# A change to a kernel

A Trainium2 kernel in Tile. Each change is traced through the code before it is run; then its result is given, and at the end why.

## The inputs

From the reference program:

~~~python
D_MODEL = 1024
BATCH = 1
SEQ = 512
DEPTH = 2
GRID_W = 64
N_Q_HEADS = 8
N_KV_HEADS = 2
HEAD_DIM = 64
Q_BLOCK = 128
ROPE_THETA = 10000.0
ATTN_WIDTH = N_Q_HEADS * HEAD_DIM
KV_WIDTH = N_KV_HEADS * HEAD_DIM
SGU_GROUPS = 8
SGU_WIDTH = 512
SGU_GROUP_DIM = SGU_WIDTH // SGU_GROUPS
SGU_CHUNK = 128
Q_END = ATTN_WIDTH
K_END = Q_END + KV_WIDTH
V_END = K_END + KV_WIDTH
Z_END = V_END + 2 * SGU_WIDTH
GA_END = Z_END + D_MODEL
IN_COLS = GA_END + D_MODEL
N_EXPERTS = 64
TOP_K = 8
N_GROUPS = 8
TOPK_GROUPS = 4
EXPERT_FF = 256
SHARED_FF = 256
ROUTED_SCALE = 2.5
MOE_BLOCK = 128
ALPHA = (2 * DEPTH) ** 0.25
BETA = (8 * DEPTH) ** -0.25
kernel_name = 'hybrid_gqa_sgu_moe_deepnorm_encoder'
_drawn_inputs = setup_inputs
def setup_inputs(seed: int = 0) -> dict:
    key = jax.random.key(seed)
    ks = jax.random.split(key, 26)
    L, D, E = DEPTH, D_MODEL, N_EXPERTS
    f32 = jnp.float32
    def nrm(k, shape, s):
        return jax.random.normal(k, shape, f32) * s
    def gain(k, shape):
        return 1.0 + 0.02 * jax.random.normal(k, shape, f32)
    w_in = nrm(ks[4], (L, D, IN_COLS), D ** -0.5)
    w_in = w_in.at[:, :, K_END:V_END].multiply(BETA)
    return {
        'x': nrm(ks[0], (BATCH, SEQ, D), 1.0),
        'c': nrm(ks[1], (BATCH, D), 1.0),
        'w_ada': nrm(ks[2], (L, D, 6 * D), 0.5 * D ** -0.5),
        'b_ada': nrm(ks[3], (L, 6 * D), 0.02),
        'w_in': w_in,
        'q_scale': gain(ks[5], (L, HEAD_DIM)),
        'k_scale': gain(ks[6], (L, HEAD_DIM)),
        'sgu_ln_g': gain(ks[7], (L, SGU_WIDTH)),
        'sgu_ln_b': nrm(ks[8], (L, SGU_WIDTH), 0.02),
        'w_spatial': nrm(ks[9], (L, SGU_GROUPS, SGU_CHUNK, SGU_CHUNK), SGU_CHUNK ** -0.5),
        'b_spatial': nrm(ks[10], (L, SGU_GROUPS, SGU_CHUNK), 0.02),
        'w_branch_a': nrm(ks[11], (L, ATTN_WIDTH, D), ATTN_WIDTH ** -0.5),
        'w_branch_b': nrm(ks[12], (L, SGU_WIDTH, D), SGU_WIDTH ** -0.5),
        'w_out': nrm(ks[13], (L, D, D), BETA * D ** -0.5),
        'ln1_g': gain(ks[14], (L, D)),
        'ln1_b': nrm(ks[15], (L, D), 0.02),
        'router_w': nrm(ks[16], (L, D, E), D ** -0.5),
        'router_bias': nrm(ks[17], (L, E), 0.01),
        'w_gate': nrm(ks[18], (L, E, D, EXPERT_FF), D ** -0.5),
        'w_up': nrm(ks[19], (L, E, D, EXPERT_FF), D ** -0.5),
        'w_down': nrm(ks[20], (L, E, EXPERT_FF, D), BETA * EXPERT_FF ** -0.5),
        'ws_gate': nrm(ks[21], (L, D, SHARED_FF), D ** -0.5),
        'ws_up': nrm(ks[22], (L, D, SHARED_FF), D ** -0.5),
        'ws_down': nrm(ks[23], (L, SHARED_FF, D), BETA * SHARED_FF ** -0.5),
        'ln2_g': gain(ks[24], (L, D)),
        'ln2_b': nrm(ks[25], (L, D), 0.02),
    }
def setup_inputs(seed=0):
    import zlib
    import numpy as np
    out = dict(_drawn_inputs(seed))
    spreads = {}
    factors = {'q_scale': 8.0,
     'k_scale': 8.0,
     'sgu_ln_g': 26.99,
     'sgu_ln_b': 31.403,
     'b_spatial': 28.137,
     'w_branch_a': 3.33}
    for name, (base, spread) in spreads.items():
        noise = np.random.default_rng([zlib.crc32(name.encode()), seed]).standard_normal(out[name].shape)
        drawn = base * np.exp(spread * noise) if base else spread * noise
        out[name] = __import__('jax').numpy.asarray(drawn.astype(out[name].dtype))
    for name, factor in factors.items():
        out[name] = (out[name] * factor).astype(out[name].dtype)
    return out
~~~

## The kernel

This version passes the check below. Parts that the changes do not touch are left out, as marked.

~~~python
import math
from contextlib import ExitStack
import numpy as np
import concourse.bass as bass
import concourse.bacc as bacc
import concourse.tile as tile
from concourse import mybir
from concourse.bass import ds, IndirectOffsetOnAxis
from concourse.bass_utils import run_bass_kernel_spmd
F32 = mybir.dt.float32
F32R = mybir.dt.float32r
BF16 = mybir.dt.bfloat16
I32 = mybir.dt.int32
AF = mybir.ActivationFunctionType
OP = mybir.AluOpType
AX = mybir.AxisListType
DEPTH = 2
D = 1024
T = 512
NT = 4
NK = 8
E = 64
NH = 8
TOP = 8
ALPHA = (2 * DEPTH) ** 0.25
BIG = 1.0e30
CAPS = [224, 192] + [160] * 2 + [128] * 8 + [96] * 19 + [64] * 27 + [32] * 6
WD_BUFS = 3
LATE = 2
PRE = 1
FIRSTS = 1
ENDS = 3
MORE = 2
AHEAD = 8
assert len(CAPS) == E
PE_FULL, PE_PART, LOAD, STORE = 14.8, 16.6, 8.7, 1.5
def _units():
# ... lines 38 to 56 left out
    while len(l64) > 1:
        blocks.append([[(l64.pop(), 0, 0, 64), (l64.pop(), 0, 64, 64)]])
    units, cur, at = [], [], 0
    for r in l96 + l64 + l32:
        off = 0
        while off < CAPS[r]:
            n = min(CAPS[r] - off, 128 - at)
            cur.append((r, off, at, n))
            off, at = off + n, at + n
            if at == 128:
                blocks.append([cur])
                cur, at = [], 0
    assert not cur
    def need(block):
        pe = sum(PE_FULL if len(u) == 1 else PE_PART for u in block)
        return LOAD * len({s[0] for u in block for s in u}) + STORE * len(block) - pe
# ... lines 73 to 82 left out
def _width(segs):
    return min((128 if col == 0 and n == 128 else 64 if col % 64 == 0 and n % 64 == 0 else 32) for _, _, col, n in segs)
def _tiles(segs):
    w = _width(segs)
    return [(i, c, w) for i, (_, _, col, n) in enumerate(segs) for c in range(col, col + n, w)]
def _pieces(col, n):
    out = []
    while n:
        w = 128 if col == 0 and n == 128 else 64 if col % 64 == 0 and n >= 64 else 32
        out.append((col, w))
        col += w
        n -= w
    return out
UNITS = _units()
C_ID, C_U, C_IO, C_P, C_T1, C_DUMP, C_KROW, C_KCOL, C_ECOL, C_HALF, C_TRI, C_CAP, C_IOJ = (
    0, 128, 256, 512, 513, 517, 518, 582, 583, 584, 585, 649, 650)
C_COS = 778
C_SIN = C_COS + 128
C_N = C_SIN + 128
# ... lines 102 to 125 left out
    ang = np.concatenate([row[:, None] * inv, col[:, None] * inv], -1).astype(np.float32)
    k[:, C_COS:C_COS + 128] = np.cos(ang).reshape(NT, 128, 32).transpose(1, 0, 2).reshape(128, 128)
    k[:, C_SIN:C_SIN + 128] = np.sin(ang).reshape(NT, 128, 32).transpose(1, 0, 2).reshape(128, 128)
    return k
_W_COLS = [("q", 0, 512), ("kv", 512, 256), ("zv", 1280, 512), ("zu", 768, 512)]
_W_G = [("ga0", 1792, 512), ("gb0", 2816, 512)], [("ga1", 2304, 512), ("gb1", 3328, 512)]
ADDS = (0, 0), (0, 0), (0, 2), (2, 4)
def trunk(tc, A):
    nc = tc.nc
    ctx = ExitStack()
    def pool(name, side="left", bufs=1):
        return tc.alloc_tile_pool(name=name, bufs=bufs, side=side, reuse_waits="tile")
    ctx.enter_context(tc.manual_schedule())
    per = pool("per")
    pp = ctx.enter_context(tc.tile_pool(name="pp", bufs=8, space=bass.MemoryType.PSUM))
    dram = ctx.enter_context(tc.tile_pool(name="dram", bufs=1, space=bass.MemoryType.DRAM))
    def psum(dt=F32):
        return pp.tile([128, 512], dt, tag="b", name="ps")
    act, dve, gp, pe = nc.scalar, nc.vector, nc.gpsimd, nc.tensor
    def acopy(out, in_):
        return act.activation(out, in_, AF.Copy)
    kc = per.tile([128, C_COS], F32, name="kc")
    cb = per.tile([128, 3 * NK], F32, name="cb")
    nc.sync.dma_start(cb, A["cT"])
    nc.sync.dma_start(kc, A["kc"][:, 0:C_COS])
    ident = kc[:, C_ID:C_ID + 128]
    x = per.tile([128, NT, D], F32, name="x")
    cond = per.tile([128, NK], F32, name="cond")
    act.activation(cond, cb[:, 0:NK], AF.Silu)
    lnc = per.tile([128, DEPTH, 4, NK], F32, name="lnc")
    identr = per.tile([128, 128], F32R, name="identr")
    ub = per.tile([128, 256], BF16, name="ub")
    ones = per.tile([128, 128], F32, name="ones")
    dve.memset(ones, 1.0)
    mhalf = per.tile([128, 40], F32, name="mhalf")
    dve.memset(mhalf, -0.5)
    xd = dram.tile([T, D], F32, name="xd")
    ysl = [dram.tile([T * TOP, D], F32, name=f"ysl{l}") for l in range(DEPTH)]
    st_am = [None]
    cols = {}
    rows = {}
    def rsqrt(out, in_, mult, eps, n):
        gp.tensor_scalar(out, in_, float(mult), float(eps), op0=OP.mult, op1=OP.add)
        gp.tensor_tensor(out, out, mhalf[:, :n], op=OP.pow)
    def ada(wtile, l, m, what):
        acc = st_am[0].tile([128, D], F32, tag="acc", name="acc")
        gp.memset(acc, 0.0)
        if "1" in what:
            gp.memset(acc[32:33, :], 1.0)
        gp.dma_start(acc[0:1, :], A["b_ada"][l:l + 1, m * D:(m + 1) * D])
        yield
        for k in range(NK):
            w = wtile([128, D], F32, "wa")
            nc.sync.dma_start(w, A["w_ada"][l, m, k])
            dve.scalar_tensor_tensor(acc, w, cond[:, k:k + 1], acc, op0=OP.mult, op1=OP.add)
            yield
        yield
        if "col" in what:
            t = per.tile([128, NK], F32, tag=f"c{m}", name=f"c{m}")
            for h in range(2):
                ps = psum()
                for j in range(4):
                    pe.transpose(ps[:, j * 128:(j + 1) * 128], acc[:, (h * 4 + j) * 128:(h * 4 + j + 1) * 128], ident)
                dve.tensor_reduce(t[:, h * 4:h * 4 + 4], ps.rearrange("p (j n) -> p j n", j=4), op=OP.add, axis=AX.X)
            cols[l, m] = t
        else:
            t = (st_am[0] if m == 2 else per).tile([128, D], F32, tag=f"r{m}", name=f"r{m}")
            for h in range(2):
                ps = psum()
                pe.matmul(ps, ones, acc[:, h * 512:(h + 1) * 512], start=True, stop=True)
                acopy(t[:, h * 512:(h + 1) * 512], ps)
            rows[l, m] = t
        yield
    KIND = {0: "col", 1: "col1", 2: "row", 3: "col", 4: "col1", 5: "row"}
    def ada_first(am):
        acc = am.tile([128, 2, D], F32, tag="u", name="acc")
        for m in range(2):
            cols[0, m] = per.tile([128, NK], F32, tag=f"c{m}", name=f"c{m}")
        def load(w, k, h):
            nc.sync.dma_start(w, A["w_ada"][0, 0:2, k, :, h * 512:(h + 1) * 512].rearrange("m p n -> p m n"))
        def add(w, k, h):
            a = acc[:, :, h * 512:(h + 1) * 512]
            if k:
                dve.scalar_tensor_tensor(a, w, cond[:, k:k + 1], a, op0=OP.mult, op1=OP.add)
            else:
                dve.tensor_scalar(a, w, cond[:, 0:1], None, op0=OP.mult)
        def total(ps, m, h):
            for j in range(4):
                pe.transpose(ps[:, j * 128:(j + 1) * 128], acc[:, m, h * 512 + j * 128:h * 512 + (j + 1) * 128], ident)
            t = cols[0, m][:, h * 4:h * 4 + 4]
            dve.tensor_reduce(t, ps.rearrange("p (j n) -> p j n", j=4), op=OP.add, axis=AX.X)
            b = cb[:, (m + 1) * NK + h * 4:(m + 1) * NK + h * 4 + 4]
            dve.scalar_tensor_tensor(t, t, float(m), b, op0=OP.add, op1=OP.add)
        return load, add, total
    def folded(name, scale, shift, g, b):
        t = per.tile([128, 2, NK], F32, tag=name, name=name)
        dve.tensor_tensor(t[:, 0], scale, g, op=OP.mult)
        dve.tensor_tensor(t[:, 1], scale, b, op=OP.mult)
        dve.tensor_tensor(t[:, 1], t[:, 1], shift, op=OP.add)
        return t[:, 0], t[:, 1]
    def split(h_out, l_out, src, on_act=True):
        (acopy if on_act else dve.tensor_copy)(h_out, src)
        dve.tensor_sub(l_out, src, h_out.bitcast(F32))
    def mm3(ps, aH, aL, wH, wL, first, last):
        pe.matmul(ps, aH, wH, start=first, stop=False)
        pe.matmul(ps, aH, wL, start=False, stop=False)
        pe.matmul(ps, aL, wH, start=False, stop=last)
    def stats(src, st=None, h=0):
        if st is None:
            st = per.tile([128, 2, 6], F32, tag="bnst", bufs=2, name="bnst")
        dve.bn_stats(st[:, h, :], src)
        return st
    def normalise(out, src, eps, on_act, st=None, both=False):
        first = 0 if st is None else 1
        for h in range(first, len(src)):
            st = stats(src[h], st, h)
        mv = per.tile([128, 4], F32, tag="bnmv", bufs=2, name="bnmv")
        dve.bn_aggr(mv[:, 0:2], st[:, 0:len(src), :])
        rsqrt(mv[:, 2:3], mv[:, 1:2], 1.0, eps, 1)
        if on_act:
            gp.tensor_scalar(mv[:, 3:4], mv[:, 0:1], mv[:, 2:3], -1.0, op0=OP.mult, op1=OP.mult)
        for h, s in enumerate(src):
            o = out[:, h * 512:(h + 1) * 512]
            if on_act and not (both and h):
                act.activation(o, s, AF.Identity, bias=mv[:, 3:4], scale=mv[:, 2:3])
            else:
                dve.tensor_scalar(o, s, mv[:, 0:1], mv[:, 2:3], op0=OP.subtract, op1=OP.mult)
    def drain(gens, n):
        while n and gens:
            try:
                next(gens[0])
                n -= 1
            except StopIteration:
                gens.pop(0)
    def turn_x(ks):
        pss = [psum() for _ in ks]
        for i in range(NT):
            for k, ps in zip(ks, pss):
                pe.transpose(ps[:, i * 128:(i + 1) * 128], x[:, i, k * 128:(k + 1) * 128], ident)
        return pss
    def mixer(l, st):
        am, wtile = st["am"], st["wtile"]
        sc, sh = st["mod"]
        att = pool("att", "right")
        bg_ada, bg_dve = st["bg"], []
        prep = []
        cur = [0]
        NW = A["wA"].shape[1]
        def ensure(n):
            while len(prep) <= min(n, NW - 5):
                w = wtile([128, D], F32, "w")
                nc.sync.dma_start(w, A["wA"][l, len(prep)])
                H = am.tile([128, D], F32R, tag="wH", bufs=3, name="wH")
                L = am.tile([128, D], F32R, tag="wL", bufs=3, name="wL")
                split(H, L, w, l == 0 or len(prep) > 0)
                prep.append((H, L))
        def step(banks, aH, aL, t, kper, N, nk, n_dve=0, alone=False):
            ensure(cur[0] if alone else cur[0] + 2)
            H, L = prep[cur[0]]
            cur[0] += 1
            for i in range(NT):
                for kk in range(kper):
                    k = t * kper + kk
                    s = slice(i * 128, (i + 1) * 128)
                    mm3(banks[i][:, :N], aH(k)[:, s], aL(k)[:, s], H[:, kk * N:(kk + 1) * N],
                        L[:, kk * N:(kk + 1) * N], k == 0, k == nk - 1)
            if alone:
                return
            drain(bg_ada, 2 if l == 0 and cur[0] > 13 else 1)
            drain(bg_dve, n_dve)
            drain(st["slow"], 2)
        def slab(nt, kper, N, aH, aL, n_dve=0, banks=None, begin=0):
            banks = banks or [psum() for _ in range(NT)]
            for t in range(begin, nt):
                step(banks, aH, aL, t, kper, N, nt * kper, n_dve)
            return banks
        ensure(0)
        hH = am.tile([128, NK, T], F32R, tag="hH", name="hH")
        hL = am.tile([128, NK, T], F32R, tag="hL", name="hL")
        h_H = lambda k: hH[:, k]
        h_L = lambda k: hL[:, k]
        def modulated(k, ps):
            hf = att.tile([128, T], F32, tag="p", bufs=4, name="hf")
            act.activation(hf, ps, AF.Identity, bias=sh[:, k:k + 1], scale=sc[:, k:k + 1])
            split(hH[:, k], hL[:, k], hf)
        turned = st["turned"] if l == 0 else turn_x(range(6))
        if l == 0:
            load, add, total = st["ada"]
            ws = [t[:, k] for t in (am.tile([128, 4, 2, 512], F32, tag="oa", name="wa1"),
                                    att.tile([128, 4, 2, 512], F32, tag="T16a", name="wa0")) for k in range(4)]
        for k in range(len(turned)):
            if k == 2:
                ensure(1)
            modulated(k, turned[k])
            if l == 0 and k == 2:
                for a in range(NK):
                    load(ws[a], a, 1)
            if l == 0:
                for a in range(*ADDS[k]):
                    add(ws[a], a, 1)
        if l == 0:
            ps = psum()
            qbanks = [psum() for _ in range(NT)]
            for t in range(2):
                step(qbanks, h_H, h_L, t, 2, 512, NK, alone=True)
            turned += turn_x(range(4, 7))
            for a in range(ADDS[3][1], NK):
                add(ws[a], a, 1)
            ensure(2)
            total(ps, 1, 1)
            total(ps, 0, 1)
            for k in range(4, 7):
                modulated(k, turned[k])
            modulated(7, *turn_x([7]))
        else:
            qbanks = None
            for k, ps in zip((6, 7), turn_x(range(6, NK))):
                modulated(k, ps)
        T16b = att.tile([128, 4096], F32, tag="T16b", name="qn16")
        qn = T16b[:, 0:2048].rearrange("p (i h d) -> p i h d", i=NT, h=NH)
        kn = att.tile([128, NT, 2, 64], F32, name="kn")
        v = att.tile([128, NT, 2, 64], F32, name="v")
        ss = att.tile([128, 40], F32, name="ss")
        ssq = ss[:, 0:32].rearrange("p (i h) -> p i h", i=NT)
        ssk = ss[:, 32:40].rearrange("p (i h) -> p i h", i=NT)
        rs = att.tile([128, 40], F32, name="rs")
        T4 = att.tile([128, 1024], F32, tag="T4", name="t4")
        q_st = att.tile([128, NT, NH, 2, 64], F32R, tag="T16a", name="q_st")
        k_st = att.tile([128, NT * 2, 2, 2, 64], F32R, tag="k_st", name="k_st")
        banks = slab(4, 2, 512, h_H, h_L, banks=qbanks, begin=2 if qbanks else 0)
        for i in range(NT):
            acopy(qn[:, i], banks[i].rearrange("p (h d) -> p h d", h=NH))
            sq = att.tile([128, 512], F32, tag="p", bufs=4, name="sq")
            act.activation(sq, banks[i], AF.Square)
            dve.tensor_reduce(ssq[:, i], sq.rearrange("p (h d) -> p h d", h=NH), op=OP.add, axis=AX.X)
        banks = slab(2, 4, 256, h_H, h_L)
        for i in range(NT):
            acopy(kn[:, i], banks[i][:, 0:128].rearrange("p (h d) -> p h d", h=2))
            acopy(v[:, i], banks[i][:, 128:256].rearrange("p (h d) -> p h d", h=2))
            sq = att.tile([128, 512], F32, tag="p", bufs=4, name="sq")
            act.activation(sq[:, 0:128], banks[i][:, 0:128], AF.Square)
            dve.tensor_reduce(ssk[:, i], sq[:, 0:128].rearrange("p (h d) -> p h d", h=2), op=OP.add, axis=AX.X)
        rsqrt(rs, ss, 1.0 / 64, 1e-6, 40)
        def rope(t, n, r, tab):
            dve.tensor_tensor(t.rearrange("p i h d -> p (i h) d"), t.rearrange("p i h d -> p (i h) d"),
                              r[:, :, None].to_broadcast([128, NT * n, 64]), op=OP.mult)
            yield
            tv = t.rearrange("p i h (d two) -> p i h d two", two=2)
            x0, x1 = tv[:, :, :, :, 0], tv[:, :, :, :, 1]
            m = NT * n * 32
            t1, t2, t3 = (a.rearrange("p (i h d) -> p i h d", i=NT, h=n)
                          for a in (T16b[:, 2048:2048 + m], T16b[:, 3072:3072 + m], T4[:, 0:m]))
            def bc(a):
                return a[:, :, None, :].to_broadcast([128, NT, n, 32])
            C0, S1, S0, C1 = tab
            dve.tensor_tensor(t1, x0, bc(C0), op=OP.mult)
            yield
            dve.tensor_tensor(t2, x1, bc(S1), op=OP.mult)
            yield
            dve.tensor_tensor(t3, x0, bc(S0), op=OP.mult)
            yield
            dve.tensor_sub(x0, t1, t2)
            yield
            dve.tensor_tensor(t1, x1, bc(C1), op=OP.mult)
            yield
            dve.tensor_add(x1, t3, t1)
            yield
        def turn_qk():
            yield from rope(kn, 2, rs[:, 32:40], st["tabk"])
            k2 = kn.rearrange("p i h d -> p (i h) d")[:, :, None, :].to_broadcast([128, NT * 2, 2, 64])
            acopy(k_st[:, :, 0], k2)
            dve.tensor_sub(k_st[:, :, 1], k2, k_st[:, :, 0].bitcast(F32))
            yield
            yield from rope(qn, NH, rs[:, 0:32], st["tabq"])
            for i in range(NT):
                acopy(q_st[:, i, :, 0, :], qn[:, i])
                dve.tensor_sub(q_st[:, i, :, 1, :], qn[:, i], q_st[:, i, :, 0, :].bitcast(F32))
                yield
        bg_dve.append(turn_qk())
        zv = am.tile([128, NT, 512], F32, tag="zv", name="zv")
        u = am.tile([128, NT, 512], F32, tag="u", name="u")
        banks = slab(4, 2, 512, h_H, h_L, 3)
        for i in range(NT):
            act.activation(zv[:, i], banks[i], AF.Gelu)
        banks = slab(4, 2, 512, h_H, h_L, 3)
        for i in range(NT):
            act.activation(u[:, i], banks[i], AF.Gelu)
        drain(bg_dve, 1000)
        kT = att.tile([128, 2, 2, T], F32R, tag="kT", name="kT")
        for kv in range(2):
            for part in range(2):
                ps = psum(F32R)
                for i in range(NT):
                    pe.transpose(ps[:, i * 128:(i + 1) * 128],
                                 k_st[:, i * 2 + kv, part].rearrange("p a d -> p (a d)"), identr)
                (acopy if part else dve.tensor_copy)(kT[:, kv, part], ps.bitcast(F32))
        qT = att.tile([128, NH, T], F32R, tag="T16b", name="qT")
        for h in range(NH):
            ps = psum(F32R)
            for i in range(NT):
                pe.transpose(ps[:, i * 128:(i + 1) * 128], q_st[:, i, h].rearrange("p a d -> p (a d)"), identr)
            (acopy if h % 2 else dve.tensor_copy)(qT[:, h], ps.bitcast(F32))
        oa = am.tile([128, 2, 4, T], F32R, tag="oa", name="oa")
        oaH, oaL = oa[:, 0], oa[:, 1]
        pTbuf = att.tile([128, 2, 2, NT, 256], F32, tag="T16a", name="pT")
        units = [(pr, qh, qt, hh) for pr in range(4) for qh in range(2) for qt in range(2) for hh in range(2)]
        S = {}
        def s0a(n):
            pr, qh, qt, hh = units[n]
            h = 2 * pr + hh
            kv = h // 4
            qs = (qh * 2 + qt) * 128
            ps = psum()
            for part in range(2):
                pe.matmul(ps, qT[:, h, qs:qs + 128], kT[:, kv, part], start=part == 0, stop=part == 1)
            sm = att.tile([128, 4], F32, tag="sm", bufs=4, name="sm")
            dve.tensor_reduce(sm[:, 0:1], ps, op=OP.max, axis=AX.X)
            dve.tensor_scalar(sm[:, 1:2], sm[:, 0:1], -0.125, None, op0=OP.mult)
            p = att.tile([128, T], F32, tag="p", bufs=4, name="p")
            act.activation(p, ps, AF.Exp, bias=sm[:, 1:2], scale=0.125, accum_out=sm[:, 2:3])
            S[n] = (p, sm)
        def s0b(n):
            p, sm = S[n]
            dve.reciprocal(sm[:, 3:4], sm[:, 2:3])
            dg = att.tile([128, 128], F32, tag="dg", bufs=3, name="dg")
            dve.tensor_scalar(dg, ident, sm[:, 3:4], None, op0=OP.mult)
            S[n] = (p, dg)
        def s1(n):
            pr, qh, qt, hh = units[n]
            p, dg = S.pop(n)
            ps = psum()
            for s in range(NT):
                pe.matmul(ps[:, s * 128:(s + 1) * 128], p[:, s * 128:(s + 1) * 128], dg, start=True, stop=True)
            (dve.tensor_copy if n % 4 == 0 else acopy)(
                pTbuf[:, (n // 4) % 2, hh, :, qt * 128:(qt + 1) * 128], ps.rearrange("p (s q) -> p s q", s=NT))
        def s2(n):
            pr, qh = units[n][:2]
            kv = pr // 2
            ps = psum()
            for s in range(NT):
                for hh in range(2):
                    pe.matmul(ps[hh * 64:(hh + 1) * 64, 0:256], v[:, s, kv, :], pTbuf[:, (n // 4) % 2, hh, s, :],
                              start=s == 0, stop=s == NT - 1)
            dst = oaH[:, pr, qh * 256:(qh + 1) * 256]
            acopy(dst, ps[:, 0:256])
            dve.tensor_sub(oaL[:, pr, qh * 256:(qh + 1) * 256], ps[:, 0:256], dst.bitcast(F32))
        n_u = len(units)
        for n in range(n_u + 6):
# ... lines 474 to 481 left out
            if n == n_u - 1:
                ensure(cur[0] + 1)
        wsp = att.tile([128, 8, 128], F32, tag="T4", name="wsp")
        gp.dma_start(wsp, A["w_sT"][l])
        sgr = []
        for nm in ("sgu_ln_g", "sgu_ln_b"):
            t = att.tile([128, 512], F32, tag="p", bufs=4, name="sgr")
            gp.dma_start(t, A[nm][l:l + 1, :].to_broadcast([128, 512]))
            sgr.append(t)
        bs = att.tile([128, 8], F32, name="bs")
        gp.dma_start(bs, A["b_sT"][l])
        wsHL = att.tile([128, 2, 8, 128], F32R, tag="T16b", name="wsHL")
        vHL = att.tile([128, 2, NT, 512], F32R, tag="T16a", name="vHL")
        def norm_v():
            split(wsHL[:, 0], wsHL[:, 1], wsp)
            yield
            for i in range(NT):
                normalise(zv[:, i], [zv[:, i]], 1e-5, False)
                yield
                dve.tensor_tensor(zv[:, i], zv[:, i], sgr[0], op=OP.mult)
                yield
                dve.tensor_tensor(zv[:, i], zv[:, i], sgr[1], op=OP.add)
                yield
                split(vHL[:, 0, i], vHL[:, 1, i], zv[:, i])
                yield
        bg_dve.append(norm_v())
        def gate(tag):
            banks = slab(4, 2, 512, h_H, h_L, 3)
            gt = att.tile([128, NT, 512], F32, tag=tag, name="gate")
            for i in range(NT):
                act.activation(gt[:, i], banks[i], AF.Sigmoid)
            return gt
        def branch(k4, aH, aL, gt, y, hs, add):
            banks = slab(2, 2, 512, aH, aL)
            for i in range(NT):
                if not add:
                    dve.tensor_tensor(y[:, i, hs], banks[i], gt[:, i], op=OP.mult)
                else:
                    dve.tensor_tensor(gt[:, i], banks[i], gt[:, i], op=OP.mult)
                    (gp if i % 2 else dve).tensor_tensor(y[:, i, hs], y[:, i, hs], gt[:, i], op=OP.add)
        ga = gate("kT")
        gb = gate("k_st")
        drain(bg_dve, 1000)
        for g2 in range(4):
            ps = psum()
# ... lines 527 to 537 left out
        y = att.tile([128, NT, D], F32, tag="T16a", name="y")
        branch(4, lambda k: oaH[:, k], lambda k: oaL[:, k], ga, y, slice(0, 512), False)
        ob = att.tile([128, 2, 4, T], F32R, tag="T16b", name="ob")
# ... lines 541 to 547 left out
        def turn_y(k, H, L):
            ps = psum()
            for i in range(NT):
                pe.transpose(ps[:, i * 128:(i + 1) * 128], y[:, i, k * 128:(k + 1) * 128], ident)
            acopy(H[:, k % 4], ps)
            dve.tensor_sub(L[:, k % 4], ps, H[:, k % 4].bitcast(F32))
        ga = gate("kT")
        y0H = am.tile([128, 4, T], F32R, tag="zv", name="y0H")
        y0L = am.tile([128, 4, T], F32R, tag="u", name="y0L")
# ... lines 557 to 561 left out
        y1H = am.tile([128, 4, T], F32R, tag="hH", name="y1H")
        y1L = am.tile([128, 4, T], F32R, tag="hL", name="y1L")
# ... lines 564 to 574 left out
        t = bring.tile([128, 2048], F32, tag="w", bufs=6, name="rw")
# ... lines 576 to 579 left out
        woH = am.tile([128, NK, 512], F32R, tag="oa", name="woH")
        woL = bring.tile([128, NK, 512], F32R, tag="L16", name="woL")
        for t in range(4):
            w = wtile([128, D], F32, "w")
            nc.sync.dma_start(w, A["wA"][l, NW - 4 + t])
            split(woH[:, 2 * t:2 * t + 2], woL[:, 2 * t:2 * t + 2], w.rearrange("p (k n) -> p k n", k=2))
        drain(bg_ada, 1000)
        gate1 = rows[l, 2]
        def resid(i, ps, hs):
            t = am.tile([128, 512], F32, tag="acc", name="t")
            dve.tensor_tensor(t, ps, gate1[:, hs], op=OP.mult)
            dve.tensor_tensor(x[:, i, hs], x[:, i, hs], t, op=OP.add)
# ... lines 592 to 601 left out
    def moe(l, st):
# ... lines 603 to 605 left out
        hT = bring.tile([128, NK, T], F32, tag="L16", name="hT")
        rw, rb = st["router"]
        ysh = bp.tile([128, NT, D], F32, name="ysh")
        sco = bp.tile([128, NT, E], F32, name="sco")
# ... lines 610 to 612 left out
        eid = bp.tile([1, E], I32, name="eid")
        more = []
        def wnew(part):
            if part == 2:
                return bp.tile([128, 2048], F32, tag="wd", bufs=WD_BUFS, name="wd")
            if more:
                more[0] += 1
                if more[0] % (6 + MORE) >= 6:
                    return more[1].tile([128, 2048], F32, tag="w2", bufs=MORE, name="we")
            return bring.tile([128, 2048], F32, tag="w", bufs=6, name="we")
        def load(which, part):
            t = wnew(part)
            if which == "shared":
                src = A["w_sh"][l, part]
            else:
                if which not in regs:
                    regs[which] = nc.sync.value_load(eid[0:1, which:which + 1], min_val=0, max_val=E - 1)
                src = A["w_exp"][l, ds(regs[which], 1), part].rearrange("o p n -> p (o n)")
            nc.sync.dma_start(t, src)
            return t
        def get(r, part):
            if (r, part) not in weights:
                weights[r, part] = load(r, part)
            return weights[r, part]
        def gate_up(xT, segs, half, ps):
            ws = [get(r, half) for r, _, _, _ in segs]
            for kk in range(4):
                k = half * 4 + kk
                for s, c, m in _tiles(segs):
                    pe.matmul(ps[c:c + m, :], xT[:, k, c:c + m], ws[s][:, kk * 512:(kk + 1) * 512],
                              start=k == 0, stop=k == NK - 1)
        def swiglu(ps, n):
            h1 = bp.tile([128, 256], F32, tag="h1", bufs=2, name="h1")
            act.activation(h1[0:n], ps[0:n, 0:256], AF.Silu)
            h = bp.tile([128, 256], F32, tag="h", bufs=2, name="h")
            dve.tensor_tensor(h[0:n], h1[0:n], ps[0:n, 256:512], op=OP.mult)
            return h
        def turn(h, n):
            ps = psum()
            for j in range(2):
                pe.transpose(ps[:, j * 128:j * 128 + n], h[0:n, j * 128:(j + 1) * 128], ident[0:n, 0:n])
            t = bp.tile([128, 2, 128], F32, tag="hTt", bufs=2, name="hTt")
            acopy(t[:, :, 0:n], ps[:, 0:256].rearrange("p (j t) -> p j t", j=2)[:, :, 0:n])
            return t
        def down(t, segs, n, wcol, y=None):
            if y is None:
                y = bp.tile([128, D], F32, tag="y", bufs=3, name="y")
# ... lines 660 to 673 left out
        SH = [("shared", 0, 0, 128)]
        sh_h = {}
        lnr = bp.tile([128, 2, D], F32, tag="xr", bufs=1, name="lnr")
        gp.dma_start(lnr[:, 0], A["ln1_g"][l:l + 1, :].to_broadcast([128, D]))
        gp.dma_start(lnr[:, 1], A["ln1_b"][l:l + 1, :].to_broadcast([128, D]))
        def shared_up(i, half):
            if half == 0:
                sh_h[i] = psum()
            gate_up(hT[:, :, i * 128:(i + 1) * 128], SH, half, sh_h[i])
            if half:
                sh_h[i] = swiglu(sh_h[i], 128)
        def shared_turn(i):
            sh_h[i] = turn(sh_h[i], 128)
        def shared_down(i):
            down(sh_h[i], SH, 128, None, ysh[:, i])
# ... lines 689 to 701 left out
        scoT = bp.tile([128, T], F32, name="scoT")
# ... lines 703 to 709 left out
        def small(shape, name, dt=F32, tag=None, keep=False):
            return (bp if keep else rt).tile(shape, dt, name=name, tag=tag or name, bufs=1)
# ... lines 712 to 779 left out
        X = small([128, NT, 2, E], "X")
# ... lines 781 to 799 left out
        XT = small([128, NT, 128], "XT")
# ... lines 801 to 804 left out
        above = small([64, E], "above", BF16)
# ... lines 806 to 814 left out
        PW = small([128, NT, E], "PW", keep=True)
        WT = small([128, NT, 196], "WT", F32R, keep=True)
# ... lines 817 to 858 left out
        def rows_of(segs):
            return sum(s[3] for s in segs)
        def onehot(segs, P, base, src):
            for r, off, col, n in segs:
                dve.tensor_tensor(P[:, :, base + col:base + col + n],
                                  kc[:, None, C_IO + off:C_IO + off + n].to_broadcast([128, NT, n]),
                                  src(r).to_broadcast([128, NT, n]), op=OP.is_equal)
# ... lines 866 to 881 left out
        def slots(P, base, segs, rank, row):
# ... lines 883 to 885 left out
            sl = bp.tile([128, 196], F32, tag="sl", bufs=2, name="sl")
            acopy(sl, ps[:, 0:196])
            it = bp.tile([128, 1], I32, tag="it", bufs=4, name="it")
# ... lines 889 to 891 left out
            wc = bp.tile([128, 1], F32, tag="wc", bufs=10, name="wc")
            ii = bp.tile([128, 1], I32, tag="ii", bufs=10, name="ii")
            tk = bp.tile([128, 1], F32, tag="tk", bufs=10, name="tk")
# ... lines 895 to 903 left out
        def scatter(y, ii):
            gp.indirect_dma_start(out=ysl[l], out_offset=IndirectOffsetOnAxis(ap=ii[:, 0:1], axis=0), in_=y,
                                  in_offset=None, bounds_check=T * TOP - 1, oob_is_err=False)
        G = {}
        Pd = {}
        Rd = {}
        def units_of(p):
            return [u_ for u_ in (2 * p, 2 * p + 1) if u_ < n_units]
        def mark_pair(p):
            if not units_of(p):
                return
            P = bp.tile([128, NT, 256], F32R, tag="P", bufs=2, name="P")
            for b_, u_ in enumerate(units_of(p)):
                onehot(UNITS[u_], P, b_ * 128, lambda r: PW[:, :, r:r + 1])
            Pd[p] = P
        def bring_pair(p):
            if not units_of(p):
                return
            P = Pd.pop(p)
            for b_, u_ in enumerate(units_of(p)):
                G[u_] = slots(P, b_ * 128, UNITS[u_], None, rowbuf[:, p % 2 * 2 + b_])
                if u_ >= n_units - LATE:
                    zero = bp.tile([128, D], F32, tag="y", bufs=3, name="zero")
                    gp.memset(zero, 0.0)
                    scatter(zero, G[u_][1])
        def turn_pair(p):
            xg = bp.tile([128, NK, 256], F32, tag="xg", bufs=2, name="xg")
            gather([rowbuf[:, p % 2 * 2 + b_] for b_ in range(len(units_of(p)))], xg)
            for b_, u_ in enumerate(units_of(p)):
                G[u_] = xg[:, :, b_ * 128:(b_ + 1) * 128], *G[u_]
        H = {}
        mark_pair(0)
        rowbuf = bring.tile([128, 4, D], F32, tag="L16", name="rowbuf")
# ... lines 937 to 952 left out
        nov = nc.values_load(ovr[0:1, 128:129], min_val=0, max_val=128)
        cur = small([128, NT], "cur", keep=True)
        off = small([128, 1], "off", keep=True)
        with tc.For_i(0, nov, 1) as j:
            rv = dve.value_load(ovr[0:1, ds(j, 1)], min_val=0, max_val=E - 1)
            rs_ = nc.sync.value_load(ovr[0:1, ds(j, 1)], min_val=0, max_val=E - 1)
            dve.tensor_copy(cur, PW[:, :, ds(rv, 1)].rearrange("p i o -> p (i o)"))
            dve.tensor_copy(off, ovo[:, ds(j, 1)])
            dve.tensor_scalar(cur, cur, off, None, op0=OP.subtract)
            es = nc.sync.value_load(eid[0:1, ds(rs_, 1)], min_val=0, max_val=E - 1)
            for part in range(3):
                t = wnew(2) if part == 2 else ch.tile([128, 2048], F32, tag="w2", bufs=MORE, name="we")
                nc.sync.dma_start(t, A["w_exp"][l, ds(es, 1), part].rearrange("o p n -> p (o n)"))
                weights["over", part] = t
            segs = [("over", 0, 0, 128)]
            P = bp.tile([128, NT, 256], F32R, tag="P", bufs=2, name="P")
            onehot(segs, P, 0, lambda r: cur[:, :, None])
            wc, idx, _ = slots(P, 0, segs, rv, rowbuf[:, 0])
            xg = bp.tile([128, NK, 256], F32, tag="xg", bufs=2, name="xg")
            gather([rowbuf[:, 0]], xg)
            ps = psum()
            gate_up(xg[:, :, 0:128], segs, 0, ps)
            gate_up(xg[:, :, 0:128], segs, 1, ps)
            t = turn(swiglu(ps, 128), 128)
            y = down(t, segs, 128, wc)
            scatter(y, idx)
        mark_pair(2)
        more += [0, ch]
        def stream():
            gp.tensor_scalar(lnr, lnr, ALPHA, None, op0=OP.mult)
            for i in range(NT):
                gp.tensor_tensor(x[:, i], x[:, i], lnr[:, 0], op=OP.mult)
                yield
                gp.tensor_tensor(x[:, i], x[:, i], lnr[:, 1], op=OP.add)
                yield
                gp.tensor_tensor(x[:, i], x[:, i], ysh[:, i], op=OP.add)
                yield
        slow = [stream()]
        lates = []
        def late_mark(tk):
            PT = bp.tile([128, T], F32R, tag="P", bufs=2, name="PT")
            t = bp.tile([128, 1], F32, tag="ix", bufs=2, name="ix")
            dve.tensor_scalar(t, tk, -256.0, None, op0=OP.add)
            dve.tensor_scalar(PT[:, 0:256], kc[:, C_IO:C_IO + 256], tk, None, op0=OP.is_equal)
            dve.tensor_scalar(PT[:, 256:512], kc[:, C_IO:C_IO + 256], t, None, op0=OP.is_equal)
            return PT
        def late(y, PT):
            yg = bp.tile([128, 2, D], F32R, tag="xg", bufs=2, name="yg")
            for h in range(2):
                hs = slice(h * 512, (h + 1) * 512)
                split(yg[:, 0, hs], yg[:, 1, hs], y[:, hs])
            lates.append((PT, yg))
        def collect():
            for i in range(NT):
                for a in range(TOP // 2):
                    t = wnew(0).rearrange("p (j d) -> p j d", j=2)
                    src = ysl[l].rearrange("(t j) d -> t j d", j=TOP)
                    nc.sync.dma_start(t, src[i * 128:(i + 1) * 128, 2 * a:2 * a + 2, :])
                    got.append(t)
        got = []
        for u_ in range(n_units + 1):
            if u_ % 2:
                mark_pair(u_ // 2 + 3)
            else:
                if u_:
                    turn_pair(u_ // 2 + 1) if units_of(u_ // 2 + 1) else None
                bring_pair(u_ // 2 + 2)
            if u_ < n_units:
                ps = psum()
                xT = G[u_][0]
                gate_up(xT, UNITS[u_], 0, ps)
            if u_ >= 1:
                t = turn(H[u_ - 1], rows_of(UNITS[u_ - 1]))
            if u_ < n_units:
                gate_up(xT, UNITS[u_], 1, ps)
                H[u_] = swiglu(ps, rows_of(UNITS[u_]))
            if u_ == 0:
                turn_pair(1)
            if u_ >= 1:
                _, wc, idx, tk = G.pop(u_ - 1)
                if u_ - 1 >= n_units - LATE:
                    PT = late_mark(tk)
                y = down(t, UNITS[u_ - 1], rows_of(UNITS[u_ - 1]), wc)
                if u_ - 1 < n_units - LATE:
                    scatter(y, idx)
                else:
                    late(y, PT)
                if u_ == n_units - LATE:
                    for v_ in range(u_, n_units):
                        for r, _, _, _ in UNITS[v_]:
                            for part in range(3):
                                get(r, part)
                    collect()
                drain(slow, 3)
        last = l == DEPTH - 1
        if last:
            lnr = bp.tile([128, 2, D], F32, tag="wd", bufs=WD_BUFS, name="lnr")
            nc.sync.dma_start(lnr[:, 0], A["ln2_g"][l:l + 1, :].to_broadcast([128, D]))
            nc.sync.dma_start(lnr[:, 1], A["ln2_b"][l:l + 1, :].to_broadcast([128, D]))
        def affine(i):
            for eng, cs in ((dve, slice(0, 640)), (gp, slice(640, 1024))):
                eng.tensor_tensor(x[:, i, cs], x[:, i, cs], lnr[:, 0, cs], op=OP.mult)
                eng.tensor_tensor(x[:, i, cs], x[:, i, cs], lnr[:, 1, cs], op=OP.add)
            nc.sync.dma_start(A["out"][i * 128:(i + 1) * 128, :], x[:, i])
        for i in range(NT):
            mine = got[i * TOP // 2:(i + 1) * TOP // 2]
            fin = [psum() for _ in range(2)]
            for n, (PT, yg) in enumerate(lates):
                for a in range(2):
                    for h in range(2):
                        pe.matmul(fin[h], PT[:, i * 128:(i + 1) * 128], yg[:, a, h * 512:(h + 1) * 512],
                                  start=n == 0 and a == 0, stop=False)
            for t in mine[:2]:
                for j in range(2):
                    dve.tensor_tensor(x[:, i], x[:, i], t[:, j], op=OP.add)
            for n, t in enumerate(mine[2:]):
                for j in range(2):
                    for h in range(2):
                        pe.matmul(fin[h], ident, t[:, j, h * 512:(h + 1) * 512], start=False, stop=n == 1 and j == 1)
            for h in range(2):
                hs = slice(h * 512, (h + 1) * 512)
                dve.tensor_tensor(x[:, i, hs], fin[h], x[:, i, hs], op=OP.add)
            normalise(x[:, i], [x[:, i, h * 512:(h + 1) * 512] for h in range(2)], 1e-5, True, both=i == NT - 1)
            if last and i:
                affine(i - 1)
        if last:
            affine(NT - 1)
        ch.release()
        bp.release()
        bring.release()
    for l in range(DEPTH):
        st = {}
        am = pool("am", "left")
        st["am"] = st_am[0] = am
        st["wtile"] = lambda shape, dt, name: am.tile(shape, dt, tag="w", bufs=4, name=name)
        if l == 0:
            first = pool("first", "right")
            load, add, total = st["ada"] = ada_first(am)
            ws = [first.tile([128, 2, 512], F32, name=f"wa{k}") for k in range(NK)]
            for k in range(NK):
                load(ws[k], k, 0)
            for i in range(NT):
                nc.sync.dma_start(x[:, i], A["x"][i * 128:(i + 1) * 128, :])
            for k in range(NK):
                add(ws[k], k, 0)
            ps = psum()
            total(ps, 1, 0)
            ps = psum()
            total(ps, 0, 0)
            st["turned"] = turn_x(range(4))
            dve.tensor_copy(identr, ident)
            dve.tensor_copy(ub[:, 0:128], kc[:, C_U:C_U + 128])
            dve.memset(ub[:, 128:256], 1.0)
            nc.sync.dma_start(lnc.rearrange("p l a j -> p (l a j)"), A["lnc"])
            first.release()
            sc, sh = cols[l, 1], cols[l, 0]
        else:
            sc, sh = folded("f1", cols[l, 1], cols[l, 0], lnc[:, l - 1, 2], lnc[:, l - 1, 3])
        todo = [(l, 2), (l, 3), (l, 4), (l, 5)] + ([(1, 0), (1, 1)] if l == 0 else [])
        st["bg"] = [ada(st["wtile"], a, m, KIND[m]) for a, m in todo]
        rot = am.tile([128, 384], F32, tag="zv", name="rot")
        gp.dma_start(rot[:, 0:256], A["kc"][:, C_COS:C_COS + 256])
        for n, what in enumerate(("q", "k")):
            g = rot[:, 256 + n * 64:320 + n * 64]
            gp.dma_start(g, A[what + "_scale"][l:l + 1, :].to_broadcast([128, 64]))
            gv = g.rearrange("p (d two) -> p d two", two=2)
            tab = []
            for fn, par in ((0, 0), (128, 1), (128, 0), (0, 1)):
                t = am.tile([128, NT, 32], F32, tag=f"tab{what}{len(tab)}", name="tab")
                gp.tensor_tensor(t, rot[:, fn:fn + 128].rearrange("p (i d) -> p i d", i=NT),
                                 gv[:, None, :, par].to_broadcast([128, NT, 32]), op=OP.mult)
                tab.append(t)
            st["tab" + what] = tab
        if l:
            lnr = am.tile([128, 2, D], F32, tag="u", name="lnr")
            gp.dma_start(lnr[:, 0], A["ln2_g"][l - 1:l, :].to_broadcast([128, D]))
            gp.dma_start(lnr[:, 1], A["ln2_b"][l - 1:l, :].to_broadcast([128, D]))
        def stream(l=l):
            if l:
                gp.tensor_scalar(lnr, lnr, ALPHA, None, op0=OP.mult)
                yield
            for i in range(NT):
                if l:
                    gp.tensor_tensor(x[:, i], x[:, i], lnr[:, 0], op=OP.mult)
                    yield
                    gp.tensor_tensor(x[:, i], x[:, i], lnr[:, 1], op=OP.add)
                else:
                    gp.tensor_scalar(x[:, i], x[:, i], ALPHA, None, op0=OP.mult)
                yield
        st["slow"] = [stream()]
        st["mod"] = sc, sh
        mixer(l, st)
        am.release()
        moe(l, st)
    per.release()
    ctx.close()
def _pack(inputs):
    f = lambda n: np.asarray(inputs[n])
    L = DEPTH
    w_in = f("w_in")
    tiles = []
    def add(cols):
        K, n = cols.shape[1:]
        kper = 1024 // n
        t = cols.reshape(L, K // 128 // kper, kper, 128, n).transpose(0, 1, 3, 2, 4)
        tiles.append(t.reshape(L, -1, 128, 1024))
    for _, c, n in _W_COLS:
        add(w_in[:, :, c:c + n])
    for h in range(2):
        for _, c, n in _W_G[h]:
            add(w_in[:, :, c:c + n])
        for nm in ("w_branch_a", "w_branch_b"):
            add(f(nm)[:, :, h * 512:(h + 1) * 512])
    for h in range(2):
        add(f("w_out")[:, :, h * 512:(h + 1) * 512])
    def expert(g, u, d):
        lead = g.shape[:-2]
        n = len(lead)
        gu = np.concatenate([g.reshape(*lead, 2, 4, 128, 256), u.reshape(*lead, 2, 4, 128, 256)], -1)
        gu = np.moveaxis(gu, n + 2, n + 1).reshape(*lead, 2, 128, 2048)
        dd = np.moveaxis(d.reshape(*lead, 1, 2, 128, 1024), n + 2, n + 1).reshape(*lead, 1, 128, 2048)
        return np.concatenate([gu, dd], n)
    out = {
        "kc": _consts(),
        "cT": np.concatenate([f("c").reshape(NK, 128), f("b_ada")[0, 0:2 * D].reshape(2 * NK, 128)]).T,
        "x": f("x").reshape(T, D),
        "w_ada": f("w_ada").reshape(L, NK, 128, 6, D).transpose(0, 3, 1, 2, 4),
        "b_ada": f("b_ada"),
        "wA": np.concatenate(tiles, 1),
        "q_scale": f("q_scale"),
        "k_scale": f("k_scale"),
        "sgu_ln_g": f("sgu_ln_g"),
        "sgu_ln_b": f("sgu_ln_b"),
        "w_sT": f("w_spatial").transpose(0, 3, 1, 2),
        "b_sT": f("b_spatial").transpose(0, 2, 1),
        "ln1_g": f("ln1_g"), "ln1_b": f("ln1_b"), "ln2_g": f("ln2_g"), "ln2_b": f("ln2_b"),
        "router_w": f("router_w").reshape(L, NK, 128, E).transpose(0, 2, 1, 3),
        "lnc": np.stack([f(n).reshape(L, NK, 128) for n in ("ln1_g", "ln1_b", "ln2_g", "ln2_b")], 1)
        .transpose(3, 0, 1, 2).reshape(128, L * 4 * NK),
        "router_bias": f("router_bias"),
        "w_exp": expert(f("w_gate"), f("w_up"), f("w_down")),
        "w_sh": expert(f("ws_gate"), f("ws_up"), f("ws_down")),
    }
    return {k: np.ascontiguousarray(v) for k, v in out.items()}
def kernel(**inputs):
    nc = bacc.Bacc("TRN2", target_bir_lowering=False, num_devices=1)
    arrays = _pack(inputs)
    A = {n: nc.dram_tensor(f"in_{n}", a.shape, mybir.dt.from_np(a.dtype), kind="ExternalInput").ap()
         for n, a in arrays.items()}
    A["out"] = nc.dram_tensor("out_0", (T, D), F32, kind="ExternalOutput").ap()
    with tile.TileContext(nc) as tc:
        trunk(tc, A)
    r = run_bass_kernel_spmd(nc, [{f"in_{n}": a for n, a in arrays.items()}], core_ids=[0])
    return r.results[0]["out_0"].reshape(1, T, D)
~~~

## The check

Each version is built for the chip and then run in the instruction-level simulator with its race detector on. The run must end, and the outputs must be finite and agree with the reference within bounds. A version can fail by a data race, a semaphore race, a deadlock, NaN or inf, wrong values, a read of memory that it has not written, or a refusal by the build. The simulator fills memory that was never written with NaN and refuses most reads of bytes that still belong to an earlier tile. Tile gives a tile its slot at its first write; tiles of one tag take their slots in the order in which the code first writes them, while other ready work may be reordered; a deadlock over slots is found when the kernel is built.

## Change 1, to the kernel above

~~~diff
--- before.py
+++ after.py
@@ -293,7 +293,7 @@
                 return
             drain(bg_ada, 2 if l == 0 and cur[0] > 13 else 1)
             drain(bg_dve, n_dve)
-            drain(st["slow"], 2)
+            drain(st["slow"], 1 if cur[0] > 6 else 0)
         def slab(nt, kper, N, aH, aL, n_dve=0, banks=None, begin=0):
             banks = banks or [psum() for _ in range(NT)]
             for t in range(begin, nt):
@@ -1129,15 +1129,15 @@
             gp.dma_start(lnr[:, 1], A["ln2_b"][l - 1:l, :].to_broadcast([128, D]))
         def stream(l=l):
             if l:
-                gp.tensor_scalar(lnr, lnr, ALPHA, None, op0=OP.mult)
+                dve.tensor_scalar(lnr, lnr, ALPHA, None, op0=OP.mult)
                 yield
             for i in range(NT):
                 if l:
-                    gp.tensor_tensor(x[:, i], x[:, i], lnr[:, 0], op=OP.mult)
+                    dve.tensor_tensor(x[:, i], x[:, i], lnr[:, 0], op=OP.mult)
                     yield
-                    gp.tensor_tensor(x[:, i], x[:, i], lnr[:, 1], op=OP.add)
+                    dve.tensor_tensor(x[:, i], x[:, i], lnr[:, 1], op=OP.add)
                 else:
-                    gp.tensor_scalar(x[:, i], x[:, i], ALPHA, None, op0=OP.mult)
+                    dve.tensor_scalar(x[:, i], x[:, i], ALPHA, None, op0=OP.mult)
                 yield
         st["slow"] = [stream()]
         st["mod"] = sc, sh
~~~

### Trace

1. The diff, hunk by hunk.
- In `step`, `drain(st["slow"], 2)` becomes `drain(st["slow"], 1 if cur[0] > 6 else 0)`. This alters when and how fast the `stream` generator advances.
- In `stream`, the scale of `lnr` and the mult/add on `x[:, i]` move from `gp` to `dve`. They touch `lnr` (pool `am`, tag `"u"`, layer 1 only) and `x` (pool `per`). Shapes and indices are unchanged.

2. Engine legality. Are the operands legal on VectorE? `lnr` and `x` are fp32 tiles in SBUF, all starting at partition 0, so both SBUF inputs of each `tensor_tensor` start in the same quadrant. No PSUM operand appears. `dve.tensor_scalar(lnr, lnr, ALPHA, None, op0=OP.mult)` runs in place over identical source and destination, with no partial shift. This closes.

3. `drain` with n = 0: `while n and gens` exits at once, so early steps do nothing. For `cur[0] <= 6` the generator has not started.

4. Trip counts of the generator. Layer 0 has four `next` calls that do work. Layer 1 has one for the scale, then two per `i`, so 1 + 8 = 9. The ninth is `x[:, 3] + lnr[:, 1]`.

5. Does the stream finish before `resid` reads `x`? The list has 46 weight tiles: 4 + 2 + 4 + 4, twice 12, and 8 for `w_out`. The last four are taken by `woH`. There remain roughly 42 numbered steps, and those above 6 far exceed nine. So `x` is scaled long before `resid`. In layer 0, `alone=True` returns before the drains, and the `turn_x` reads for the mixer precede the first drain in either version. This closes for the values of `x`.

6. Lifetime of `lnr`. It is `am.tile([128, 2, D], F32, tag="u", name="lnr")`. Pool `am` comes from `pool("am", "left")` with `bufs=1`, and neither tile passes `bufs`. The mixer later makes `u = am.tile([128, NT, 512], F32, tag="u", name="u")`, so both share a single slot of 8192 bytes per partition. When does `u` receive its first write relative to the last read of `lnr`?

7. Layer 1 by hand. `qbanks = None`, so `slab(4, 2, 512, ...)` runs steps with `cur[0]` = 1 to 4, and `slab(2, 4, 256, ...)` gives 5 and 6. No drain of the stream occurs in these six.
- The zv slab gives 7, 8, 9, 10: the scale of `lnr`; mult for i=0; add for i=0; mult for i=1.
- The zu slab gives 11, 12, 13, 14: add for i=1; mult for i=2; add for i=2; mult for i=3.
- Then `act.activation(u[:, i], banks[i], AF.Gelu)` writes `u` for the first time.
Eight advances have been made by then; the ninth is missing. No left-out line lies between the zu slab and that write.

8. Comparison with the old rate: two per step spent the nine advances by `cur[0]` = 5, before `u`. The new count is one short.

9. Where does the ninth advance fall? The next printed `step` is in `ga = gate("kT")`, `cur[0]` = 15, after attention. The left-out lines in the attention loop could advance it sooner, but they still follow the write of `u`.

10. What does that order do? The slot of `lnr` is freed only after all its accessors, including the DVE add of `lnr[:, 1]` onto `x[:, 3]`. The Gelu into `u` must wait for that free. Could the DVE add run anyway? `trunk` enters `tc.manual_schedule()`, so the written order is the natural reading. The add stands on VectorE behind the attention work, such as `dve.reciprocal(sm[:, 3:4], sm[:, 2:3])`, whose input comes from `act.activation(p, ps, AF.Exp, ...)`. That Exp stands on ScalarE behind the Gelu. The Trainium skill states that ScalarE and VectorE queues are strict FIFO. The loop is: Gelu waits for the add, the add waits behind the reciprocal, the reciprocal waits for Exp, Exp waits behind the Gelu.

11. Could it instead be a stale read? That would need the slot handed over with a reader outstanding; the release depends on every accessor, so the wait is never met rather than skipped. Hoisting the add ahead of attention on VectorE would break the cycle.

12. Other places. In layer 0 no `lnr` exists, and its four advances at 7 to 10 touch only `x`. Tag `"zv"` with `rot` is unaffected: its readers are traced before the mixer starts.

13. Weighing. The single fault found is the one-slot tag `"u"` in layer 1, where the last read of `lnr` is issued one step after the first write of `u`. The forecast is a cycle over slots, found when the kernel is built.

Verdict before the run: it deadlocks (chance of passing: 4 in 100).

### Result

The version deadlocked.

~~~text
DeadlockException: Deadlock detected!
Tile u_8857 (needed by I-9167, InstActivation from kernel.py::412) is waiting for a slot of tag 'u' (without tag= or offset=, a tile's tag is its name) of pool 'am' (bufs=1); all of that tag's slots are held by lnr_8464.
Tile w_9980 (needed by I-9981, InstDMACopy from kernel.py::277) is waiting for a slot of tag 'w' (without tag= or offset=, a tile's tag is its name) of pool 'am' (bufs=4); all of that tag's slots are held by w_9893, w_9937, wa_9923, wa_9967.
Tile ps_9221 (needed by I-9222, InstMatmult from kernel.py::426) is waiting for a slot of tag 'b' of pool 'pp' (bufs=8); all of that tag's slots are held by ps_9012, ps_9013, ps_9014, ps_9015, ps_9178, ps_9190, ps_9203, ps_9215.
If the tiles on a line above must be live at the same time, raise bufs= for their tag or give some of them another tag.
  line 1203, in kernel: with tile.TileContext(nc) as tc:
~~~

## Trying a fix

Steps 7 to 10 found it: `u_8857`, needed by the Gelu of I-9167, waits for the one slot of tag `u` in pool `am`, held by `lnr_8464`. The `w` and `ps` lines fit work stalled behind it. The threshold `cur[0] > 6` supplies eight advances by `cur[0]` = 14; the repair must supply nine.

~~~diff
--- before.py
+++ after.py
@@ -294,5 +294,5 @@
             drain(bg_ada, 2 if l == 0 and cur[0] > 13 else 1)
             drain(bg_dve, n_dve)
-            drain(st["slow"], 1 if cur[0] > 6 else 0)
+            drain(st["slow"], 1 if cur[0] > 5 else 0)
         def slab(nt, kper, N, aH, aL, n_dve=0, banks=None, begin=0):
             banks = banks or [psum() for _ in range(NT)]
~~~

Steps 6 to 14 now give nine advances, so the last add from `lnr` is written before the first Gelu into `u`; there is no slack beyond that. The scale of `lnr` comes one step earlier and needs only its two loads, which are issued before the mixer. In layer 0 the first scale of `x` still follows every `turn_x` read for the mixer. No tile or space is added. A second fault hidden by the first seems unlikely. Chance of passing: 93 in 100.

The patched version passed the check.

The run confirms that nine advances by `cur[0]` = 14 build and give right values; it does not show what the `w` and `ps` tiles waited for, and the patched version was not run on a chip. The patch cures the fault for the check. It keeps the move to `dve` and the slower rate, and gives up one step of the later start.

## Why change 1 failed

The deciding rule is Tile's: a slot passes on only when its holder is released, and a release waits for every accessor. Every use of the old tile must therefore be written where it can run before the first write of the tile that takes its slot. Before the change, two advances per step ended the stream by step 5, ahead of both GELU slabs.

On a chip. The build stops while the instructions are being ordered, so no program exists and nothing reaches a chip.

The trace in hindsight. The forecast was right. Step 7, with the nine advances of step 4, decided it, and the patched version, one advance earlier, passed.

The counts in step 5 hold: 14 + 24 + 8 is 46, and 46 less four is 42.

Step 10's ring of waits rests on taking `manual_schedule` as written order; the message confirms the slot pair, not each edge. The result settles step 11: the build stopped on the slot, with no stale read.

To carry over. When a background generator is slowed or delayed, count its advances up to the first write of the tile that takes the same slot, and check that its last use of the old tile can run before that write; where instructions keep their written order, it must not stand, on its engine, behind that write or behind work that waits for it.
